# A change to a kernel

A Trainium2 kernel in Tile for eight cores. Each change is traced through the code before it is run; then its result is given, and at the end why.

## The inputs

From the reference program:

~~~python
D_MODEL = 1024
BATCH = 1
SEQ = 1024
DEPTH = 2
CTX_LEN = 256
GRID_W = 64
ROPE_THETA = 10000.0
NORM_EPS = 1e-6
RET_HEADS = 4
RET_DK = 32
RET_DV = 64
RET_CHUNK = 128
RET_WIDTH = RET_HEADS * RET_DV
MLA_HEADS = 8
MLA_Q_RANK = 384
MLA_KV_RANK = 256
MLA_NOPE = 64
MLA_ROPE = 32
MLA_DV = 64
MLA_SCALE = (MLA_NOPE + MLA_ROPE) ** -0.5
ATTN_BLOCK = 128
MLA_WIDTH = MLA_HEADS * MLA_DV
POOL_WINDOWS = (2, 4, 8, 16)
POOL_GROUP = 64
POOL_WIDTH = 4 * POOL_GROUP
MIX_WIDTH = RET_WIDTH + MLA_WIDTH + POOL_WIDTH
IN_SECTIONS = (RET_HEADS * RET_DK, RET_HEADS * RET_DK, RET_WIDTH, RET_WIDTH,
               MLA_Q_RANK, MLA_KV_RANK, MLA_ROPE, POOL_WIDTH)
IN_WIDTH = 2 * RET_HEADS * RET_DK + 2 * RET_WIDTH + MLA_Q_RANK + MLA_KV_RANK + MLA_ROPE + POOL_WIDTH
D_FF = 2816
CONV_WIDTH = 3
kernel_name = 'hybrid_ret_mla_pool_prefix_dit'
~~~

The reference program's inputs, by name, type and shape, before any split over the cores:

~~~text
x: bfloat16 [1, 1024, 1024]
c: bfloat16 [1, 1024]
ctx: bfloat16 [1, 256, 1024]
c_ctx: bfloat16 [1024]
w_mod: bfloat16 [2, 1024, 6144]
b_mod: bfloat16 [2, 6144]
norm1_g: bfloat16 [2, 1024]
w_in: bfloat16 [2, 1024, 1696]
ret_decay_f: bfloat16 [2, 4]
ret_decay_b: bfloat16 [2, 4]
mla_q_norm_g: bfloat16 [2, 384]
w_uq: bfloat16 [2, 384, 768]
mla_kv_norm_g: bfloat16 [2, 256]
w_ukv: bfloat16 [2, 256, 1024]
pool_w: bfloat16 [2, 4, 64, 64]
pool_scale: bfloat16 [2, 256]
w_out: bfloat16 [2, 1024, 1024]
norm2_g: bfloat16 [2, 1024]
w_up: bfloat16 [2, 1024, 5632]
conv_w: bfloat16 [2, 3, 5632]
conv_b: bfloat16 [2, 5632]
w_down: bfloat16 [2, 2816, 1024]
final_norm_g: bfloat16 [1024]
~~~

## The kernel

This version passes the check below. Parts that the changes do not touch are left out, as marked.

~~~python
import numpy as np
import ml_dtypes
import concourse.bass as bass
from concourse import mybir
from concourse.bass import ds
from concourse.libnrt import PhysicalAddress, get_dma_mask_from_physical, logical_to_physical_core_id
BF = mybir.dt.bfloat16
F32 = mybir.dt.float32
ALU = mybir.AluOpType
ACT = mybir.ActivationFunctionType
AX = mybir.AxisListType
GROUPS = [list(range(8))]
R8 = ("core_a", "core_b", "hbm")
P = 128
# ... lines 15 to 18 left out
NT = 160
# ... lines 20 to 43 left out
def _tables():
# ... lines 45 to 47 left out
    qc = np.zeros((P, 8, NT), np.float32)
# ... lines 49 to 55 left out
    for r in range(8):
        sl, sc = slice(128 * r, 128 * r + 128), slice(32 * r, 32 * r + 32)
# ... lines 58 to 60 left out
        hc = np.zeros((8, 16, 4, 32), np.float32)
        if r > 0:
            h[r - 1, 8:] = bl[:, 128 * r - 8:128 * r, sl].transpose(1, 0, 2)
            hc[r - 1, 8:] = bc[:, 32 * r - 8:32 * r, sc].transpose(1, 0, 2)
        if r < 7:
            h[r + 1, :8] = bl[:, 128 * r + 128:128 * r + 136, sl].transpose(1, 0, 2)
            hc[r + 1, :8] = bc[:, 32 * r + 32:32 * r + 40, sc].transpose(1, 0, 2)
        pb[r, :, 512:1024] = h.reshape(P, 512)
        pb[r, :, 1152:1280] = hc.reshape(P, 128)
# ... lines 70 to 107 left out
    cf[:, 547] = np.minimum(t, 31)
    for h in range(4):
        cf[32 * h:32 * h + 32, 548 + h] = 1
    cf[:, 552:556] = cf[:, 548:552] * KS
    return _bf(cb), cf, _bf(pb), pf
def kernel(tc, ins, outs):
    nc = tc.nc
    out = outs[0]
    V, A, G, T, S = nc.vector, nc.scalar, nc.gpsimd, nc.tensor, nc.sync
    cbn, cfn, pbn, pfn = _tables()
    cb_d, cf_d = nc.inline_tensor(cbn, name="cb_tab"), nc.inline_tensor(cfn, name="cf_tab")
    pb_d, pf_d = nc.inline_tensor(pbn, name="pb_tab"), nc.inline_tensor(pfn, name="pf_tab")
    pid = nc.partition_id()
    sb = tc.sbuf_pool(name="sb", bufs=1)
    wp = tc.sbuf_pool(name="wp", bufs=NB)
    ps = tc.tile_pool(name="ps", bufs=8, space=bass.MemoryType.PSUM)
    with sb as sb, wp as wp, ps as ps:
        def after(inst, first, sync=False):
            first = getattr(first, "ins", first)
            kind = mybir.DependencyClass.Sync if sync else mybir.DependencyClass.NoSync
# ... lines 128 to 135 stand in the diff
        st0 = tl([32, 128], BF, "st0")
        S.dma_start(out=st0[0:8, :], in_=ins["c"][0].rearrange("(a f) -> a f", f=128))
        S.dma_start(out=st0[8:16, :], in_=ins["c_ctx"].rearrange("(a f) -> a f", f=128))
        cb = tl([P, 1584], BF, "cb")
        G.dma_start(out=cb[:, 0:128], in_=cb_d[:, 0:128])
        cf = tl([P, 556], F32, "cf")
        G.dma_start(out=cf[:], in_=cf_d[:])
        lgr = tl([P, 2, 2, 4], BF, "lgr")
        for f, nm in enumerate(("ret_decay_f", "ret_decay_b")):
            A.dma_start(out=lgr[:, :, f, :], in_=ins[nm][:, :].partition_broadcast(P))
        wm0 = tl([P, 8, 256], BF, "wm0")
        S.dma_start(out=wm0[:], in_=ins["w_mod"][0].rearrange("(k p) n -> p k n", p=P)[:, :, ds(pid * 256, 256)])
        xin = tl([P, 1024], BF, "xin")
        xcin = tl([32, 1024], BF, "xcin")
        A.dma_start(out=xin[:], in_=ins["x"][0])
        A.dma_start(out=xcin[:], in_=ins["ctx"][0])
        off = {}
        stg = [tl([P, 128], BF, f"stg{i}") for i in range(4)]
        cur = [0]
        def stage(key, ap, per, eng):
            n = ap.shape[0]
# ... lines 157 to 159 left out
            while done < n:
                i, r = divmod(cur[0], P)
                m = min(n - done, P - r)
                d_ = eng.dma_start(out=stg[i][r:r + m, :], in_=ap[done:done + m, :])
                if eng is S:
# ... lines 165 to 186 left out
        def wdma(dst, src):
            i = S.dma_start(out=dst, in_=src)
# ... lines 189 to 193 left out
        def wdma2(dst, src):
            wdma(dst[:, 0:4], src[:, 0:4])
            wdma(dst[:, 4:8], src[:, 4:8])
        def wtile():
            return wp.tile([P, 8, 512], BF, name="w", tag="w", bufs=NB)
# ... lines 199 to 244 left out
        def load_ffn(l):
            w = ins["w_up"][l].rearrange("(k p) (ab n) -> p k ab n", p=P, ab=2)
            ups = []
            for c in range(11):
                t = wp.tile([P, 8, 2, 256], BF, name="w", tag="w", bufs=NB)
# ... lines 250 to 254 left out
            for c in range(6):
                t = wp.tile([P, 4, 1024], BF, name="w", tag="w", bufs=NB)
# ... lines 257 to 262 left out
        ident = cb[:, 0:128]
# ... lines 264 to 274 left out
        pt = pa([P, 16], BF)
        T.transpose(pt[:], st0[0:16, :], ident[0:16, 0:16])
        cr = tl([P, 16], F32, "cr")
        V.tensor_copy(cr[:], pt[:])
# ... lines 279 to 285 left out
        modT = [tl([P, 48, 2], F32, f"modT{l}") for l in range(2)]
        def mod_mm(dst, wt, m0, n):
            pm = pa([P, n, 2])
# ... lines 289 to 292 left out
            V.tensor_copy(dst, pm[:])
# ... lines 294 to 296 left out
        def gather(dst, src, pat, stream=None):
            with tc.collective(replica_groups=GROUPS, shared_outs=[dst], sems=1) as c:
                inc = c.remote_dma_broadcast_einops(dst, src, remote_sem=c.sems[0], repeat=pat)
                gate.append(c.last_trigger)
                c.wait_inc(c.sems[0], inc, acquire=[dst])
        def a2a(dst, src, pat, **kw):
            with tc.collective(replica_groups=GROUPS, shared_outs=[dst], sems=1) as c:
                inc = c.remote_dma_broadcast_einops(dst, src, remote_sem=c.sems[0], rearrange=pat, **kw)
                c.wait_inc(c.sems[0], inc, acquire=[dst])
        gather(mr0[:], ms0[:], "R p m a -> S p R m a")
        xT = tl([P, 8, NT], F32, "xT")
        for k in range(8):
            pt = pa([P, NT], BF)
            T.transpose(pt[:, 0:128], xin[:, 128 * k:128 * k + 128], ident)
            T.transpose(pt[:, 128:160], xcin[:, 128 * k:128 * k + 128], ident[0:32, 0:32])
            (V.tensor_copy if k % 2 else A.copy)(xT[:, k, :], pt[:])
# ... lines 313 to 315 left out
        vT = tl([P, 4, 128], F32, "vT")
        def vec_tile(i):
            n = (126, 128, 128, 120)[i]
            pt = pa([P, 128], BF)
            T.transpose(pt[:, 0:n], stg[i][0:n, :], ident[0:n, 0:n])
            V.tensor_copy(vT[:, i, 0:n], pt[:, 0:n])
        vf = vT[:].rearrange("p a b -> p (a b)")
        def vec(key, n):
            return vf[:, off[key]:off[key] + n]
        vec_tile(0)
        V.tensor_tensor(modT[0][:, 0:16, :], mr0[:].rearrange("p r m a -> p (r m) a"),
# ... lines 327 to 346 left out
        def decay_kd(l, step=2):
            if step != 1:
                kd = tl([P, 4, 4], F32, f"kd{l}")
                for i in range(4):
                    (G if l else V).tensor_scalar(kd[:, i, :], lgh[:, l, i % 2, :], cf[:, 544 + i:545 + i], None, ALU.mult)
                decs[l] = [kd]
            if step:
                A.activation(decs[l][0][:], decs[l][0][:], ACT.Exp)
# ... lines 355 to 364 left out
        def dec_tab(l):
            D, TF, TB, TC, co, rows = decs[l][1:7]
            for dst, r, n in zip((TF, TB, TC), rows, (128, 128, 32)):
                (G if l else V).tensor_tensor(dst[:], r[:, 0:n].unsqueeze(1).to_broadcast([P, 4, n]),
# ... lines 369 to 373 left out
        def dec_e(l, h):
            if h == 0:
                es[l] = sb.tile([P, 2, 4, 128], F32, name="dtmp", tag="W", bufs=1)
            if l:
                if h < 2:
                    G.tensor_tensor(es[l][:, h], cf[:, 128 * h:128 * h + 128].unsqueeze(1).to_broadcast([P, 4, 128]),
                                    lgh[:, l, h, :].unsqueeze(2).to_broadcast([P, 4, 128]), ALU.mult)
                elif h == 2:
                    G.tensor_tensor(es[l][:, 0], es[l][:, 0], es[l][:, 1], ALU.add)
                return
            es0 = es[l][:, 0]
            V.tensor_scalar(es0[:, h, :], cf[:, 0:128], lgh[:, l, 0, h:h + 1], None, ALU.mult)
            V.scalar_tensor_tensor(es0[:, h, :], cf[:, 128:256], lgh[:, l, 1, h:h + 1], es0[:, h, :], ALU.mult, ALU.add)
# ... lines 387 to 390 left out
        hT = tl([P, 8, NT], BF, "hT")
        h2e = tl([P, 8, 164], BF, "h2e")
        K_aug = sb.tile([97, 1280], BF, name="K_aug", tag="xin", bufs=1)
        Q_aug = sb.tile([97, 1280], BF, name="Q_aug", tag="xcin", bufs=1)
# ... lines 395 to 399 left out
        ckv_all = tl([P, 2, 8, NT], BF, "ckv_all")
        kr_all = tl([32, 8, NT], BF, "kr_all")
        ea = tl([P, 2, 256], BF, "ea")
        def rstd_from(dst, psum):
            A.activation(dst, psum, ACT.Ln, bias=epsc[0:dst.shape[0], :])
            A.activation(dst, dst, ACT.Exp, scale=-0.5)
        def warm(n, rhs=None):
            if rhs is None:
                rhs = last_sq[0][:, 0:4, 0:128]
            pw = pa([P, 4, 128])
            for _ in range(n):
                T.matmul(pw[:], lhsT=ident, rhs=rhs, start=True, stop=True)
        last_sq = [None]
        lctp = [None]
        def modnorm(n, a, sh, outap, he=None, keep=0):
            sq = tl([P, 8, NT], BF, "sq")
            last_sq[0] = sq
            for q_ in range(4):
                s_ = slice(2 * q_, 2 * q_ + 2)
                if q_ == 3 or (q_ == 1 and n > 128):
                    V.tensor_tensor(sq[:, s_, 0:n], xT[:, s_, 0:n], xT[:, s_, 0:n], ALU.mult)
                else:
                    i = A.activation(sq[:, s_, 0:n], xT[:, s_, 0:n], ACT.Square)
                    if lctp[0] is not None:
                        after(i, lctp[0])
            lctp[0] = None
            pn = pa([P, NT])
            for k in range(8):
                T.matmul(pn[:, 0:n], lhsT=ones[:, 0, :], rhs=sq[:, k, 0:n], start=(k == 0), stop=(k == 7))
            if keep:
                warm(keep)
            rs = tl([P, NT], F32, "rs")
            rstd_from(rs[:, 0:n], pn[:, 0:n])
            hl = None
            if he is not None:
                for c, cols in enumerate((slice(0, 128, 127), slice(128, 160, 31))):
# ... lines 436 to 443 left out
            def rest(trigger=None):
                xn = sb.tile([P, 8, NT], F32, name="xn", tag="yT", bufs=1)
                for q_ in range(4):
                    s_ = slice(2 * q_, 2 * q_ + 2)
                    i = (G if q_ == 3 and (he is None or n == 128) else V).tensor_tensor(xn[:, s_, 0:n], xT[:, s_, 0:n], rs[:, 0:n].unsqueeze(1).to_broadcast([P, 2, n]), ALU.mult)
                    if hl is not None:
# ... lines 450 to 455 left out
                if n > 128:
                    xcn = sb.tile([P, 8, 32], F32, name="xcn", tag="ctp", bufs=1)
                    for h_ in (slice(0, 4), slice(4, 8)):
                        c_ = xcn[:, h_, :]
                        i = G.tensor_tensor(c_, xn[:, h_, 128:n], a[:, h_, 1:2].to_broadcast([P, 4, n - 128]), ALU.mult)
                        if trigger is not None:
                            after(i, trigger)
                        G.tensor_tensor(outap(h_, 1), c_, sh[:, h_, 1:2].to_broadcast([P, 4, n - 128]), ALU.add)
                return lv, la_
            return rest
        def scale_vec(l, which, key):
            a = tl([P, 8, 2], F32, f"a{which}{l}")
            s0 = 8 if which == 1 else 32
            V.tensor_scalar_add(a[:], modT[l][:, s0:s0 + 8, :], 1.0)
            V.tensor_tensor(a[:], a[:], vec(f"{key}{l}", 8).unsqueeze(2).to_broadcast([P, 8, 2]), ALU.mult)
            return a
        def mixer(l, win, sm, last):
            nq = 128 if last else 160
            wa, wb, wc, wd = win
            wuq, wukv, wpl = sm
            ENG = mybir.EngineType
            Gst = sb.tile([P, 8, 4, 64], BF, name="Gst", tag="wm0", bufs=1)
            cq_all = tl([P, 3, 8, NT], BF, "cq_all")
            shared = [ckv_all[:], kr_all[:], cq_all[:], Gst[:], ea[:]]
# ... lines 480 to 486 stand in the diff
                    T.matmul(po, lhsT=wt[:, k, c0:c0 + m], rhs=hT[:, k, 0:n], start=(k == 0), stop=(k == 7))
            def lat_sum(pt, n, nt, onesi):
                sq = tl([P, 3, NT], BF, "lsq", 2)
                A.activation(sq[:, 0:nt, 0:n], pt[:, 0:nt, 0:n], ACT.Square)
                pn = pa([P, NT])
                def rest(gkey, dst):
                    for k in range(nt):
                        T.matmul(pn[:, 0:n], lhsT=ones[:, onesi, :], rhs=sq[:, k, 0:n], start=(k == 0), stop=(k == nt - 1))
                    rs = tl([P, NT], F32, "lrs", 2)
                    rstd_from(rs[:, 0:n], pn[:, 0:n])
                    gv = vec(gkey, nt)
                    for k in range(nt):
                        V.scalar_tensor_tensor(dst[:, k, 0:n], pt[:, k, 0:n], gv[:, k:k + 1], rs[:, 0:n], ALU.mult, ALU.mult)
                return rest
            ckv, cq, kr = tl([P, 2, NT], BF, "ckv"), tl([P, 3, NT], BF, "cq"), tl([32, NT], BF, "kr")
            qk, vt = tl([P, 256], BF, "qk"), tl([P, 256], BF, "vt")
            cft, kvc = tl([P, 6, 32], BF, "cft"), tl([32, 384], BF, "kvc")
            vc = kvc[:, 128:384]
            qkT = tl([P, 2, NT], BF, "qkT")
# ... lines 506 to 511 left out
            yB = sb.tile([P, 4, NT], BF, name="yB", tag="yT", bufs=1)
            yA = tl([P, 4, NT], BF, "yA")
            gt, ge = tl([P, 2, NT], F32, "gt"), tl([P, 2, NT], F32, "ge")
            qb = tl([P, 3, 4, NT], BF, "qb")
            def keys(lo, hi):
                pn = pa([64, 512])
# ... lines 518 to 521 left out
            def queries(r0, r1, c):
                ts_ = slice(128, 160) if c else slice(0, 128)
                qd = Qcv if c else Qv
                w_ = 32 if c else 128
                pq2 = pa([P, r1 - r0, w_])
# ... lines 527 to 534 left out
            def vals(lo, hi):
                pv = pa([P, 5, 64])
                for i in range(lo, hi):
                    for k in range(2):
                        lw = ckv_all[:, k, i, 0:128] if i < 8 else ccf[:, k, 128 * i - 1024:128 * i - 896]
                        T.matmul(pv[:, i - lo, :], lhsT=lw, rhs=wukv[:, k, 64:128], start=(k == 0), stop=(k == 1))
                A.copy(V_aug[:, lo:hi, 0:64], pv[:])
            gps = [None]
            def gate_in(m):
                if m == 0:
                    gps[0] = pa([P, 2, NT])
                proj(gps[0][:, m, 0:nq], wd, 128 * m, 128, nq)
            def gate_copy():
                A.copy(gt[:, :, 0:nq], gps[0][:, :, 0:nq])
                G.tensor_scalar(ge[:, :, 0:nq], gt[:, :, 0:nq], -80.0, None, ALU.max)
            def gate_exp(func=ACT.Exp):
                A.activation(ge[:, :, 0:nq], ge[:, :, 0:nq], func, scale=-1.0 if func is ACT.Exp else 1.0,
                             bias=onec[:] if func is ACT.Ln else 0.0)
            def gate_out():
                G.tensor_tensor(gt[:, :, 0:nq], gt[:, :, 0:nq], ge[:, :, 0:nq], ALU.mult)
            with tc.manual_schedule(engines={ENG.PE, ENG.DVE, ENG.Activation, ENG.Pool}):
                def row_max(qs_, pieces):
                    nms = tl([P, 4], F32, "nms", 4)
                    nm = tl([P, 1], BF, "nm", 4)
                    def chunk(i, lo, hi):
                        p1 = pb_([P, 512])
                        T.matmul(p1[:, 0:hi - lo], lhsT=Q_aug[0:96, qs_], rhs=K_aug[0:96, lo:hi], start=True, stop=True)
# ... lines 562 to 567 left out
                    def place():
                        pr = pa([P, 128])
                        T.matmul(pr[96:97, :], lhsT=nm[:], rhs=ident, start=True, stop=True, tile_position=(0, 96))
                        A.copy(Q_aug[96:97, qs_], pr[96:97, :])
                    return [lambda i=i, p=p: chunk(i, *p) for i, p in enumerate(pieces)], place
                tiles, cst = {}, {}
                def open_tile(r):
                    tiles[r] = row_max(slice(128 * r, 128 * r + 128), ((0, 512), (512, 1024), (1024, 1280)))
                    return tiles[r][0]
# ... lines 577 to 579 left out
                with tc.collective(replica_groups=GROUPS, shared_outs=shared, sems=3) as cc:
                    def send(dst, src, pat, sem):
                        return cc.remote_dma_broadcast_einops(dst, src, remote_sem=cc.sems[sem], repeat=pat)
                    warm(8 if l == 0 else 6)
# ... lines 584 to 586 left out
                    pk = pa([P, 2, NT])
# ... lines 588 to 590 left out
                    pkr = pa([64, NT])
                    for k in range(8):
                        T.matmul(pkr[:], lhsT=wkr[:, k, :], rhs=hT[:, k, :], start=(k == 0), stop=(k == 7))
                    if l == 0:
                        decay_kd(0)
                    V.tensor_copy(wuq[:, :, 96:112], wuq[:, :, 80:96])
                    V.tensor_copy(wuq[:, :, 112:128], wuq[:, :, 64:80])
                    kt1, kt2 = tl([32, NT], F32, "kt1"), tl([32, NT], F32, "kt2")
# ... lines 599 to 607 left out
                    pq = pa([P, 3, NT])
# ... lines 609 to 618 left out
                    if l == 0:
                        load_mod2()
                        for h in range(4):
                            dec_e(0, h)
# ... lines 623 to 629 left out
                    pl_ = pa([P, 512])
                    for k in range(8):
                        T.matmul(pl_[:], lhsT=hT[:, k, 0:128], rhs=wc[:, k, :], start=(k == 0), stop=(k == 7))
                    m0 = 1 if last else 0
                    pcf = pa([P, 4, 32])
                    for m in range(m0, 4):
                        for k in range(8):
                            T.matmul(pcf[:, m, :], lhsT=wc[:, k, 128 * m:128 * m + 128], rhs=hT[:, k, 128:160], start=(k == 0), stop=(k == 7))
# ... lines 638 to 641 left out
                    cosb = pf[:, 0:16].unsqueeze(1).to_broadcast([P, 16, 16])
                    sinb = pf[:, 16:32].unsqueeze(1).to_broadcast([P, 8, 16])
                    V.tensor_tensor(rt1[:].rearrange("p g b f -> p (g b) f"), src.rearrange("p g b f -> p (g b) f"), cosb, ALU.mult)
                    V.tensor_tensor(rt2[:, :, 0, :], src[:, :, 1, :], sinb, ALU.mult)
                    V.tensor_tensor(rt2[:, :, 1, :], src[:, :, 0, :], sinb, ALU.mult)
                    qkv4 = qk[:].rearrange("p (g b f) -> p g b f", g=8, b=2)
                    V.tensor_tensor(qkv4[:, :, 0, :], rt1[:, :, 0, :], rt2[:, :, 0, :], ALU.subtract)
                    V.tensor_tensor(qkv4[:, :, 1, :], rt1[:, :, 1, :], rt2[:, :, 1, :], ALU.add)
                    A.copy(vt[:], pl_[:, 256:512])
                    A.copy(cft[:, m0:4], pcf[:, m0:4])
                    if not last:
                        A.copy(qkT[:, :, 128:160], pcf[:, 0:2])
                    kd = decs[l][0]
                    kw, kwc = tl([P, 2, 128], BF, "kw"), tl([32, 2, 128], BF, "kwc")
                    for f in range(2):
                        G.tensor_tensor(kw[:, f, :].rearrange("p (h d) -> p h d", h=4), qk[:, 128:256].rearrange("p (h d) -> p h d", h=4),
                                        kd[:, f, :].unsqueeze(2).to_broadcast([P, 4, 32]), ALU.mult)
                    keys(0, 512)
                    keys(512, 1024)
                    keys(1024, 1280)
# ... lines 662 to 679 stand in the diff
                    A.copy(qkT[:, :, 0:128], ptr[:])
                    ptc = pa([32, 5, 128], BF)
                    for m in range(1, nm_):
                        T.transpose(ptc[:, m - 1, :], cft[:, m, :], ident)
                    A.copy(kvc[:].rearrange("p (m f) -> p m f", m=3), ptc[:, 0:3])
                    if not last:
                        A.copy(xc[:].rearrange("p (m f) -> p m f", m=2), ptc[:, 3:5])
# ... lines 687 to 709 stand in the diff
                            hs = slice(32 * h, 32 * h + 32)
                            for f in range(2):
                                T.matmul(pst[hs, 2 * i + f, :], lhsT=kk[:, f, hs], rhs=vv[:, 64 * h:64 * h + 64], start=True, stop=True,
# ... lines 713 to 730 stand in the diff
                    for i, t_ in enumerate((TQ, TF, TB)):
                        G.tensor_tensor(qb[:, i, :, 0:128], qTb, t_[:], ALU.mult)
                    if not last:
                        qTc = qkT[:, 0, 128:160].unsqueeze(1).to_broadcast([P, 4, 32])
                        for i, t_ in enumerate((TQ[:, :, 0:32], TF[:, :, 0:32], TC[:])):
                            G.tensor_tensor(qb[:, i, :, 128:160], qTc, t_, ALU.mult)
                    cc.wait_inc(cc.sems[2], i2, acquire=[Gst[:], ea[:]])
                Ss = AD = ADc = pO = dT = pS = pd = None
                def ret_scores():
                    nonlocal AD, ADc
                    pA = pa([P, 4, 128])
                    T.matmul(pA[:], lhsT=qkT[:, 1, 0:128], rhs=qb[:, 0, :, 0:128], start=True, stop=True)
                    AD = tl([P, 4, 128], BF, "AD")
                    V.tensor_tensor(AD[:], pA[:], D[:], ALU.mult)
                    if not last:
                        pA2 = pa([32, 4, 32])
                        T.matmul(pA2[:], lhsT=qkT[:, 1, 128:160], rhs=qb[:, 0, :, 128:160], start=True, stop=True)
                        ADc = tl([32, 4, 32], BF, "ADc")
                        V.tensor_tensor(ADc[:], pA2[:], D[0:32, :, 0:32], ALU.mult)
                nk = 2 if last else 4
# ... lines 751 to 762 left out
                def ret_prefix(part):
                    nonlocal Ss, pS
                    if part == 0:
                        pS = pa([P, 4, 64])
                        Ss = tl([P, 4, 64], BF, "Ss")
                    o = slice(2, 4) if part == 2 else slice(0, 2)
                    if part < 2 or not last:
                        for r in range(8):
                            T.matmul(pS[:, o, :], lhsT=ident, rhs=W[:, r, 2 * part:2 * part + 2, :], start=(part == 0 and r == 0),
# ... lines 772 to 774 left out
                def ret_sum(heads_):
                    nonlocal pO
                    pO = pa([P, 2, NT])
                    parts = [(h, slice((h % 2) * 64, (h % 2) * 64 + 64), (0, (h % 2) * 64)) for h in range(4)]
                    seq = []
                    for h, o, tp in parts:
                        po, hs = pO[o, h // 2, 0:128], slice(64 * h, 64 * h + 64)
                        seq += [(po, vt[:, hs], AD[:, h, :], tp), (po, Ss[:, 0, :], qb[:, 1, h, 0:128], tp), (po, Ss[:, 1, :], qb[:, 2, h, 0:128], tp)]
                        if not last:
                            po = pO[o, h // 2, 128:160]
                            seq += [(po, Ss[:, 2, :], qb[:, 1, h, 128:160], tp), (po, Ss[:, 3, :], qb[:, 2, h, 128:160], tp)]
                    if not last:
                        for h, o, tp in parts:
                            seq.append((pO[o, h // 2, 128:160], vc[:, 64 * h:64 * h + 64], ADc[:, h, :], tp))
                    halves(seq)
                osq, ors = tl([P, 2, NT], BF, "osq"), tl([P, 2, NT], F32, "ors")
                def ret_sq():
                    A.activation(osq[:, :, 0:nq], pO[:, :, 0:nq], ACT.Square)
                def ret_norm():
                    pn2 = pa([P, 2, NT])
# ... lines 795 to 797 left out
                def ret_out():
                    V.tensor_tensor(ors[:, :, 0:nq], ors[:, :, 0:nq], gt[:, :, 0:nq], ALU.mult)
                    V.tensor_tensor(yB[:, 0:2, 0:nq], pO[:, :, 0:nq], ors[:, :, 0:nq], ALU.mult)
                def pool_in(gs_):
                    nonlocal dT
                    pd = pa([P, 2, NT])
                    parts = [(g, slice((g % 2) * 64, (g % 2) * 64 + 64), (0, (g % 2) * 64), slice(64 * g, 64 * g + 64)) for g in range(4)]
                    seq = []
                    for g, o, tp, gs in parts:
                        seq.append((pd[o, g // 2, 0:128], xp[:, gs], pb[:, 128 * g:128 * g + 128], tp))
                        seq.append((pd[o, g // 2, 0:128], ea[:, 0, gs], pb[:, 512 + 128 * g:640 + 128 * g], tp))
                        if not last:
                            seq.append((pd[o, g // 2, 128:160], ea[:, 1, gs], pb[:, 1152 + 32 * g:1184 + 32 * g], tp))
                    if not last:
                        for g, o, tp, gs in parts:
                            seq.append((pd[o, g // 2, 128:160], xc[:, gs], pb[0:32, 1024 + 32 * g:1056 + 32 * g], tp))
                    halves(seq)
                    dT = tl([P, 2, NT], BF, "dT")
                    A.copy(dT[:, :, 0:nq], pd[:, :, 0:nq])
                def pool_out():
                    py = pa([P, 2, NT])
                    for i in range(2):
                        T.matmul(py[:, i, 0:nq], lhsT=wpl[:, i, :], rhs=dT[:, i, 0:nq], start=True, stop=True)
                    for i in range(2):
                        A.activation(yB[:, 2 + i, 0:nq], py[:, i, 0:nq], ACT.Copy, scale=vec(f"pl{l}", 2)[:, i:i + 1])
# ... lines 823 to 832 stand in the diff
                            pts[kp] = tl([P, 2, 256], BF, "pT", 4)
# ... lines 834 to 840 stand in the diff
                                        kt = 2 * kp + i
                                        T.matmul(pts["pv"][:, qi, :], lhsT=pts[kp][:, i, 128 * qi:128 * qi + 128], rhs=V_aug[:, kt, 0:65],
                                                 start=(kt == 0 and qi == 0), stop=(kt == 9), skip_group_check=True)
                                return
                            for i in range(2):
                                n_ = 2 * kp + i
                                T.matmul(pts["pv"][:], lhsT=V_aug[:, kts[n_], :], rhs=pts[kp][:, i, :],
                                         start=(n_ == 0), stop=(n_ == len(kts) - 1))
                        def recip():
                            pts["rc"] = tl([64, 256], F32, "rc", 2)
                            A.activation(pts["rc"][:], pts["pv"][64:128, :], ACT.Ln)
                            A.activation(pts["rc"][:], pts["rc"][:], ACT.Exp, scale=-1.0)
                        def norm(g):
                            rcl = tl([P, 2], F32, "rcl", 2)
                            V.reciprocal(rcl[:], pts["pv"][:, :, 64])
                            V.tensor_tensor(ysend[:, 2 * g:2 * g + 2, :], pts["pv"][:, :, 0:64], rcl[:].unsqueeze(2).to_broadcast([P, 2, 64]), ALU.mult)
                        def finish():
                            V.tensor_tensor(dst, pts["pv"][0:64, :], pts["rc"][:], ALU.mult)
                        return scores, values, recip, finish, norm
                    def mod_send():
                        return cc.remote_dma_broadcast_einops(mr1[:], ms1[:], remote_sem=cc.sems[2], repeat="R p m a -> S p R m a")
# ... lines 862 to 868 stand in the diff
                        def ctx_send():
                            hc[3]()
                            cst["inc"] = cc.remote_dma_broadcast_einops(ycr[:], ycs[:], remote_sem=cc.sems[1],
                                                                        rearrange="R (a p) S t -> S (R p) a t", sizes={"a": 4})
                    plan, first = {}, {}
                    def at(t, *ops):
                        plan.setdefault(t, []).extend(ops)
                    for j in range(3, 18):
                        t = (j - 3) * 14 // 15
                        first[t] = first.get(t, []) + [chunks[j]]
                        if j % 3 == 2:
                            at(t + 1, tiles[j // 3 + 2][1])
# ... lines 881 to 890 stand in the diff
                    at(12, gate_exp)
                    at(13, gate_out)
                    at(5, lambda: pool_in((0, 1)))
                    at(7, pool_out)
                    for i in range(3):
                        at(8 + i, lambda i=i: ret_prefix(i))
                    if not last:
                        ct = [row_max(slice(1024 + 128 * j, 1152 + 128 * j), ((1024, 1280),)) for j in range(2)]
                        at(10, *ct[0][0], *ct[1][0])
                        at(11, ct[0][1], ct[1][1])
# ... lines 901 to 909 stand in the diff
                            at(13, lambda h=h: dec_e(1, h))
                    wo = wouts[l]
                    op = [None] * 8
                    def out_part(m):
                        if m == 0:
# ... lines 915 to 926 stand in the diff
                            heads[t // 5][0](t % 5)
                        if t >= 2:
                            g = (t - 2) // 5
                            heads[g][1]((t - 2) % 5)
                            if (t - 2) % 5 == 4:
                                heads[g][4](g)
# ... lines 933 to 946 stand in the diff
                        G.tensor_copy(yA[:, :, 128:160], ycr[:])
# ... lines 948 to 954 stand in the diff
                if not last:
                    mod_add(modT[0][:, 16:48, :], mr1, "bm0", 16, 4)
                if l == 0:
                    dec_end(1)
                for m in range(8):
                    for k in range(4):
                        T.matmul(op[m][:, 0:nq], lhsT=wo[0][:, k, 128 * m:128 * m + 128], rhs=yA[:, k, 0:nq], start=False, stop=(k == 3),
                                 skip_group_check=True)
                ctp = tl([P, 8, 32], F32, "ctp")
                for ms in ((0, 1), (2,), (3,), (4,), (5,), (6,), (7,)):
                    for m in ms:
                        V.scalar_tensor_tensor(xT[:, m, 0:128], op[m][:, 0:128], modT[l][:, 16 + m, 0:1], xT[:, m, 0:128], ALU.mult, ALU.add)
                    if not last:
                        for m in ms:
                            lctp[0] = A.activation(ctp[:, m, :], op[m][:, 128:160], ACT.Copy, scale=modT[l][:, 16 + m, 1:2])
                if not last:
                    for m in (0, 4):
                        V.tensor_tensor(xT[:, m:m + 4, 128:160], xT[:, m:m + 4, 128:160], ctp[:, m:m + 4, :], ALU.add)
                if l == 0:
                    mod_rest_mm()
        def layer(l, win, sm, last):
            nq = 128 if last else 160
            mixer(l, win, sm, last)
            a2 = scale_vec(l, 2, "n2")
            he = tl([P, 8, 4], BF, "he")
            norm_rest = modnorm(nq, a2, modT[l][:, 24:32, :], lambda k, c: h2e[:, k, 131:163] if c else h2e[:, k, 1:129], he, 8 if l == 0 else 6)
            with tc.collective(replica_groups=GROUPS, shared_outs=[HB[:]] + ([mr2[:]] if l == 0 else []), sems=2 if l == 0 else 1) as cc:
                i0 = cc.remote_dma_broadcast_einops(HB[:, 1:9], he[:], remote_sem=cc.sems[0], repeat="R p k e -> S p R k e")
                ends = norm_rest(cc.last_trigger)
# ... lines 984 to 987 left out
            if l == 0:
                mod_add(modT[1][:], mr2, "bm1", 0, 6)
            V.tensor_copy(h2e[:, :, 0:1], HB[:, ds(pid, 1), :, 1:2].rearrange("p o k e -> p (o k) e"))
            lastc = V.tensor_copy(h2e[:, :, 129:130], HB[:, ds(pid + 2, 1), :, 0:1].rearrange("p o k e -> p (o k) e"))
            if not last:
                V.tensor_copy(h2e[:, :, 130:131], HB[:, ds(pid, 1), :, 3:4].rearrange("p o k e -> p (o k) e"))
                lastc = V.tensor_copy(h2e[:, :, 163:164], HB[:, ds(pid + 2, 1), :, 2:3].rearrange("p o k e -> p (o k) e"))
            ne_ = 130 if last else 164
            no = ne_ - 2
            after(A.preload_act_table_set("silu_and_others"), ends[1])
            ups, dns = ffns[l]
            act = sb.tile([P, 22, 162], BF, name="act", tag="cq_all", bufs=1)
            cbv = vec(f"cb{l}", 44)
            cwv = [vec(f"cw{3 * l + k}", 44) for k in range(3)]
            for j in range(22):
                wt = ups[j // 2]
                cv = []
                for ab in range(2):
                    pu = (pb_ if (2 * j + ab) % 8 in (2, 5, 7) else pa)([P, 164])
# ... lines 1007 to 1018 left out
            if last:
                pts = [pb_([P, 4, 128], BF) for _ in range(2)]
                pn = pb_([P, 1])
            for m in range(8):
                po = pa([P, 162])
# ... lines 1024 to 1026 left out
                V.scalar_tensor_tensor(xT[:, m, 0:128], po[:, 0:128], modT[l][:, 40 + m, 0:1], xT[:, m, 0:128], ALU.mult, ALU.add)
                if last:
                    if m == 0:
                        ym = sb.tile([P, 8, 128], BF, name="ym", tag="hT", bufs=1)
                        sqm = sb.tile([P, 8, 128], BF, name="sqm", tag="sq", bufs=1)
                    A.activation(ym[:, m, :], xT[:, m, 0:128], ACT.Copy, scale=vec("fn0", 8)[:, m:m + 1])
                    V.tensor_tensor(sqm[:, m, :], xT[:, m, 0:128], xT[:, m, 0:128], ALU.mult)
                else:
                    V.scalar_tensor_tensor(xT[:, m, 128:160], po[:, 130:162], modT[l][:, 40 + m, 1:2], xT[:, m, 128:160], ALU.mult, ALU.add)
            after(A.preload_act_table_set("natural_log_exp_and_others"), lsilu)
            if last:
                for m in range(8):
                    T.transpose(pts[m // 4][:, m % 4, :], ym[:, m, :], ident)
                for m in range(8):
                    T.matmul(pn[:], lhsT=sqm[:, m, :], rhs=ones[:, 0, 0:1], start=(m == 0), stop=(m == 7), skip_group_check=True)
                return pts, pn
# ... lines 1043 to 1061 left out
        def mod_rest_mm():
            pm = pa([P, 6, 2])
# ... lines 1064 to 1068 left out
        def mod_add(dst, src, key, m0, n):
            V.tensor_tensor(dst.rearrange("p (r m) a -> p r m a", r=8), src[:],
                            vec(key, 48)[:, m0:m0 + 8 * n].rearrange("p (r m) -> p r m", r=8).unsqueeze(3).to_broadcast([P, 8, n, 2]), ALU.add)
        layer(0, wins[0], sms[0], False)
        pts, pn = layer(1, wins[1], sms[1], True)
        rs = tl([P, 1], F32, "rsf")
        rstd_from(rs[:], pn[:])
        ob = [sb.tile([P, 512], BF, name=f"ob{i}", tag=("xcin", "xin")[i], bufs=1) for i in range(2)]
        oall = [ffns[1][0][7 + i][:].rearrange("p r a b -> p r (a b)") for i in range(2)]
        A.activation(ob[0][:], pts[0][:].rearrange("p a b -> p (a b)"), ACT.Copy, scale=rs[:, 0:1])
        V.tensor_scalar(ob[1][:], pts[1][:].rearrange("p a b -> p (a b)"), rs[:, 0:1], None, ALU.mult)
        with tc.collective(replica_groups=GROUPS, shared_outs=oall, sems=2) as cc:
            for arm in tc.SwitchCoreId([mybir.EngineType.Pool]):
# ... lines 1082 to 1087 left out
                dst = PhysicalAddress.from_phys(phys(0))
                for i in range(2):
                    cc.remote_dma(oall[i][:, rank, :], ob[i][:], remote_sem=cc.sems[i], pid=dst.pnc, routing_id=dst.rid,
# ... lines 1091 to 1096 left out
~~~

## The check

Each version is built for the chip and then run in the instruction-level simulator with its race detector on. The run must end, and the outputs must be finite and agree with the reference within bounds. A version can fail by a data race, a semaphore race, a deadlock, NaN or inf, wrong values, a read of memory that it has not written, or a refusal by the build. The simulator fills memory that was never written with NaN and refuses most reads of bytes that still belong to an earlier tile. Tile gives a tile its slot at its first write; tiles of one tag take their slots in the order in which the code first writes them, while other ready work may be reordered; a deadlock over slots is found when the kernel is built.

## Change 1, to the kernel above

~~~diff
--- before.py
+++ after.py
@@ -128,8 +128,12 @@
             tc.add_manual_dep(inst.ins, first.name, mybir.DependencyInfo(kind, mybir.DependencyReason.DATA), reason="order")
         def tl(shape, dt, name, bufs=None):
             return sb.tile(shape, dt, name=name, tag=name, bufs=bufs or 1)
-        def pa(shape, dt=F32):
-            return ps.tile(shape, dt, name="pa", tag="a", bufs=5)
+        turn = [0, False]
+        def pa(shape, dt=F32, tag=None):
+            if tag is None:
+                tag = "a" if turn[1] else "asasv"[turn[0] % 5]
+                turn[0] += not turn[1]
+            return ps.tile(shape, dt, name="pa", tag=tag, bufs={"a": 2, "s": 2, "v": 1}[tag])
         def pb_(shape, dt=F32):
             return ps.tile(shape, dt, name="pb_", tag="b", bufs=3)
         A.preload_act_table_set("natural_log_exp_and_others")
@@ -480,7 +484,7 @@
             if l == 0:
                 decay_prelim()
             a1 = scale_vec(l, 1, "n1")
-            ends = modnorm(160, a1, modT[l][:, 0:8, :], lambda k, c: hT[:, k, 128 * c:128 + 32 * c])()
+            ends = modnorm(160, a1, modT[l][:, 0:8, :], lambda k, c: hT[:, k, 128 * c:128 + 32 * c], keep=7 if l else 0)()
             wkr = tl([P, 8, 64], BF, "wkr")
             def proj(po, wt, c0, m, n):
                 for k in range(8):
@@ -662,18 +666,21 @@
                     queries(0, 4, 0)
                     queries(4, 8, 0)
                     run(open_tile(0))
+                    t1 = open_tile(1)
+                    ne = 1 if last else 2
+                    nm_ = 4 if last else 6
                     pp = pa([P, 256])
                     for k in range(8):
                         T.matmul(pp[:], lhsT=hT[:, k, 0:128], rhs=wd[:, k, 256:512], start=(k == 0), stop=(k == 7))
                     A.copy(xp[:], pp[:])
-                    ne = 1 if last else 2
-                    nm_ = 4 if last else 6
                     if not last:
                         pcx = pa([P, 2, 32])
                         for m in range(2):
                             for k in range(8):
                                 T.matmul(pcx[:, m, :], lhsT=wd[:, k, 256 + 128 * m:384 + 128 * m], rhs=hT[:, k, 128:160], start=(k == 0), stop=(k == 7))
                         A.copy(cft[:, 4:6], pcx[:])
+                    t1[0]()
+                    t1[1]()
                     ptr = pa([P, 2, 128], BF)
                     T.transpose(ptr[:, 0, :], qk[:, 0:128], ident)
                     T.transpose(ptr[:, 1, :], qk[:, 128:256], ident)
@@ -687,23 +694,19 @@
                     for f in range(2):
                         G.tensor_tensor(kwc[:, f, :].rearrange("p (h d) -> p h d", h=4), kvc[:, 0:128].rearrange("p (h d) -> p h d", h=4),
                                         kd[0:32, 2 + f, :].unsqueeze(2).to_broadcast([32, 4, 32]), ALU.mult)
-                    t1 = open_tile(1)
-                    t1[0]()
-                    if last:
-                        gate_in(0)
+                    t1[2]()
+                    tiles[0][1]()
+                    vals(0, 5)
+                    chunks = []
+                    for r in range(2, 8):
+                        chunks += open_tile(r)
+                    chunks[0]()
                     pe = pa([16, 2, 256])
                     T.matmul(pe[:, 0, :], lhsT=sel, rhs=xp[:], start=True, stop=True)
                     if not last:
                         T.matmul(pe[:, 1, :], lhsT=selc, rhs=xc[:], start=True, stop=True)
                     A.copy(ed[:, 0:ne], pe[:, 0:ne])
                     i2 = send(ea[:, 0:ne, :], ed[:, 0:ne, :], "R p a f -> S (R p) a f", 2)
-                    t1[1]()
-                    vals(0, 5)
-                    t1[2]()
-                    tiles[0][1]()
-                    if last:
-                        gate_in(1)
-                        gate_copy()
                     pst = pa([P, 4, 64])
                     for i, (kk, vv) in enumerate(((kw, vt), (kwc, vc))):
                         for h in range(4):
@@ -713,18 +716,14 @@
                                          tile_position=(0, 32 * h))
                     A.copy(st[:], pst[:])
                     i2 += send(Gst[:], st[:], "R p a f -> S p R a f", 2)
+                    chunks[1]()
+                    tiles[1][1]()
                     vals(5, 10)
                     if l == 0:
                         gate.append(cc.last_trigger)
                         load_rest()
-                    chunks = []
-                    for r in range(2, 8):
-                        chunks += open_tile(r)
-                    chunks[0]()
-                    chunks[1]()
                     if l == 0:
                         mod_mm(ms1[:], wms[1], 0, 4)
-                    tiles[1][1]()
                     chunks[2]()
                     D, TF, TB, TC, co = decs[l][1:6]
                     qTb = qkT[:, 0, 0:128].unsqueeze(1).to_broadcast([P, 4, 128])
@@ -823,10 +822,11 @@
                 ycr = tl([P, 4, 32], BF, "ycr")
                 ysend, yr = tl([P, 8, 64], BF, "ysend"), tl([P, 8, 64], BF, "yr")
                 with tc.collective(replica_groups=GROUPS, shared_outs=[yr[:]] + ([] if last else [ycr[:]]) + ([] if last or l else [mr1[:]]), sems=1 if last else 3) as cc:
-                    def attend(qs_, kts, dst):
+                    pvt = [None]
+                    def attend(qs_, kts, dst, slot=None):
                         pts = {}
                         def scores(kp):
-                            p2 = pa([P, 2, 256])
+                            p2 = pa([P, 2, 256], tag="s")
                             for i in range(2):
                                 kt = kts[2 * kp + i]
                                 T.matmul(p2[:, i, :], lhsT=K_aug[:, 128 * kt:128 * kt + 128], rhs=Q_aug[:, qs_], start=True, stop=True)
@@ -834,7 +834,12 @@
                             A.activation(pts[kp][:], p2[:], ACT.Exp, scale=SCALE)
                         def values(kp):
                             if kp == 0:
-                                pts["pv"] = pa([P, 256] if dst is not None else [P, 2, 65])
+                                if dst is not None:
+                                    pts["pv"] = pa([P, 256])
+                                elif slot == 0:
+                                    pvt[0] = pa([P, 3, 2, 65], tag="v")
+                                if dst is None:
+                                    pts["pv"] = pvt[0][:, slot % 3]
                             if dst is None:
                                 for i in range(2):
                                     for qi in range(2):
@@ -862,7 +867,8 @@
                     if l == 0:
                         cst["mod"] = mod_send()
                     weigh()
-                    heads = [attend(slice(256 * g, 256 * g + 256), list(range(10)), None) for g in range(4)]
+                    turn[1] = True
+                    heads = [attend(slice(256 * g, 256 * g + 256), list(range(10)), None, g) for g in range(4)]
                     if not last:
                         ycs = tl([64, 8, 32], BF, "ycs")
                         hc = attend(slice(1024, 1280), [8, 9], ycs[:].rearrange("p s t -> p (s t)"))
@@ -881,10 +887,9 @@
                     at(1, tiles[2][1])
                     if not last:
                         at(1, lambda: queries(0, 8, 1))
-                    if not last:
-                        at(1, lambda: gate_in(0))
-                        at(2, lambda: gate_in(1))
-                        at(3, gate_copy)
+                    at(1, lambda: gate_in(0))
+                    at(2, lambda: gate_in(1))
+                    at(3, gate_copy)
                     at(4, ret_scores)
                     at(10, gate_exp)
                     at(11, lambda: gate_exp(ACT.Ln))
@@ -901,9 +906,9 @@
                         at(13, lambda: hc[0](0))
                         at(15, lambda: hc[1](0), hc[2])
                         at(16, ctx_send)
-                    at(12, lambda: ret_sum((0, 1)), ret_sq)
-                    at(14, ret_norm)
-                    at(16, ret_out)
+                    at(14, lambda: ret_sum((0, 1)), ret_sq)
+                    at(15, ret_norm)
+                    at(17, ret_out)
                     if l == 0:
                         at(13, lambda: decay_kd(1, 0))
                         for h in range(4):
@@ -915,12 +920,12 @@
                             b_ = pb_([P, 2, NT])
                             op[0], op[1] = b_[:, 0, :], b_[:, 1, :]
                         elif m > 1:
-                            op[m] = (pb_ if m < 4 else pa)([P, NT])
+                            op[m] = pb_([P, NT]) if m < 4 else pa([P, NT], tag="as"[m % 2])
                         for n_, k in enumerate((6, 7, 4, 5)):
                             T.matmul(op[m][:, 0:nq], lhsT=wo[1][:, k - 4, 128 * m:128 * m + 128], rhs=yB[:, k - 4, 0:nq],
                                      start=(n_ == 0 and m != 1), stop=False, skip_group_check=True)
                     for m in range(4):
-                        at(18 + m if m else 17, lambda m=m: out_part(m))
+                        at(18 + m if m else 18, lambda m=m: out_part(m))
                     for t in range(22):
                         run(first.get(t, []))
                         if t < 20:
@@ -933,14 +938,20 @@
                         run(plan.get(t, []))
                     i0 = cc.remote_dma_broadcast_einops(yr[:], ysend[:], remote_sem=cc.sems[0], rearrange="R p S f -> S p R f")
                     if l == 0:
-                        for i in range(1, 4):
-                            vec_tile(i)
                         decay_kd(1, 1)
                         dec_rows(1)
                         dec_tab(1)
                     for m in range(4, 8):
                         out_part(m)
-                    warm(4)
+                    if l == 0:
+                        pt = pa([P, 3, 128], BF, tag="v")
+                        for i in range(1, 4):
+                            T.transpose(pt[:, i - 1, :], stg[i][:], ident)
+                        V.tensor_copy(vT[:, 1:4, :], pt[:])
+                    pw = pa([P, 4, 128], tag="v")
+                    for _ in range(2 if l == 0 else 4):
+                        T.matmul(pw[:], lhsT=ident, rhs=last_sq[0][:, 0:4, 0:128], start=True, stop=True)
+                    turn[1] = False
                     if not last:
                         cc.wait_inc(cc.sems[2], cst["mod"], acquire=[mr1[:]])
                         cc.wait_inc(cc.sems[1], cst["inc"], acquire=[ycr[:]])
@@ -948,7 +959,7 @@
                     cc.wait_inc(cc.sems[0], i0, acquire=[yr[:]])
                 yr2 = tl([P, 4, 8, 16], BF, "yr2")
                 V.tensor_copy(yr2[:], yr[:].rearrange("p r (a f) -> p a r f", a=4))
-                ptm = pa([P, 4, 128], BF)
+                ptm = pa([P, 4, 128], BF, tag="v")
                 for a_ in range(4):
                     T.transpose(ptm[:, a_, :], yr2[:, a_].rearrange("p r f -> p (r f)"), ident)
                 V.tensor_copy(yA[:, :, 0:128], ptm[:])
~~~

### Trace

1. The hunks in order.
 - Helper: `pa` changes from tag "a" with `bufs=5` to tags "a" (2), "s" (2) and "v" (1), with `turn` choosing; "b" keeps 3.
 - `modnorm(..., keep=7 if l else 0)`: extra warm matmuls in one PSUM tile.
 - Prefix: `open_tile(1)` moves ahead of `pp`; `t1[0]`, `t1[1]` and `t1[2]`, the places, `vals` and chunks move; early `gate_in` for the last layer is removed.
 - `attend`: new `slot` and `pvt`; scores use tag "s"; the four heads share one "v" tile `[P, 3, 2, 65]`.
 - `turn[1] = True` before the heads.
 - Plan: `gate_in` and `gate_copy` at 1 to 3 for both layers; `ret_sum` 12→14, `ret_norm` 14→15, `ret_out` 16→17; `out_part(0)` 17→18; `op[4..7]` on tags "a" and "s".
 - Tail: `vec_tile(1..3)` becomes one "v" tile with three full transposes; warm goes to "v"; `turn[1] = False`; `ptm` on "v".

2. PSUM space. 2 + 2 + 1 + 3 = 8 slots, one bank each. The Trainium skill (PSUM) gives 8 banks of 2 KiB per partition. The new `[P, 3, 2, 65]` F32 tile is 390 × 4 = 1560 bytes, and the `[P, 3, 128]` BF tile is 768 bytes. Both fit a bank.

3. Rotation. With `turn[1]` False, calls 0..4 take a, s, a, s, v, then repeat, so every tag is reused at a distance that fits its buffer count: five consecutive tiles occupy five banks. A middle trip (call 7) is "a" and, if both "a" slots are still held (calls 2 and 5), waits until one of those two tiles is released. This resembles the old five-slot ring.

4. Do the heads overwrite each other in one bank? Head 0 allocates `pvt[0]`; heads 1 and 2 use indices 1 and 2; head 3 uses `3 % 3 = 0`. `start=(kt == 0 and qi == 0)` clears the bits of the whole bank, not its data. Head g+1 starts at t = 5(g+1)+2, after head g's last values at t = 5g+6, so no other group in that bank is open. For qi = 1 the bits are clear and its first matmul overwrites. Head 3 reuses region 0 after `norm(0)` at t = 6; its first write is at t = 17. Column ranges 0, 1 and 2 are otherwise disjoint, and Tile orders two engines on one bank. The data survive.

5. Live "a" tiles while `turn[1]` is True, two slots. At t = 1, `queries(0, 8, 1)` takes `pq2`, the place takes `pr`, and `gps` lives until `gate_copy` at t = 3. `ret_scores` at 4, pooling at 5 and 7, and `pS` over 8 to 10 each leave one slot for short-lived tiles. For j = 17 the chunk lies at t = 14·14//15 = 13, so the last place is at 14.

6. Times 14 to 17 in layer 0 need more care.
 - t = 14: `ret_sum` writes `pO = pa([P, 2, NT])`. Its last reader is `ret_out` on V, `V.tensor_tensor(yB[:, 0:2, 0:nq], pO...)`, now at 17. One "a" slot is held over 14..17.
 - t = 15, in plan order: `at(15, lambda: hc[1](0), hc[2])` stands before `at(15, ret_norm)`. For `hc`, `dst is not None`, so `pts["pv"] = pa([P, 256])` takes the second "a" slot. Its readers are `recip` on A at 15 and `finish` on V, `V.tensor_tensor(dst, pts["pv"][0:64, :], pts["rc"][:], ALU.mult)`. `finish` is `hc[3]`, called in `ctx_send` at 16.
 - t = 15, next: `ret_norm` opens `pn2 = pa([P, 2, NT])`, a third "a" tile with both slots live.

7. Can `pn2` simply wait? It needs `finish` (t = 16) or `ret_out` (t = 17) to be done. `ret_out` uses `ors`, which `ret_norm` appears to produce from `pn2` (the body is partly left out), so that release probably lies behind `pn2` itself. The other release is `finish`, on V at t = 16. What precedes it on V? At t = 16, (16 − 2) % 5 = 4, so the loop calls `heads[2][4](2)`, which is `norm(2)`, before `run(plan.get(t, []))`. `norm(2)` runs `V.reciprocal(rcl[:], pts["pv"][:, :, 64])`, which needs the values matmuls of kp = 4 at t = 16. Those are on T, after the `pn2` matmul of t = 15.

8. The chain therefore closes: T at `pn2` waits for V `finish`; V `finish` stands behind V `norm(2)`; V `norm(2)` waits for T values at t = 16; those stand behind T `pn2`. This rests on T and V keeping the written order, which is what `tc.manual_schedule(engines={ENG.PE, ENG.DVE, ENG.Activation, ENG.Pool})` requests by its name; its definition is not printed. The earlier placement had five slots and did not need this release. Layer 1 has no `hc` and escapes, but layer 0 comes first.

9. Could another tag serve `pn2`? With `turn[1]` True and no tag argument, `tag = "a"` always; "s" goes only to scores and `op`. `turn[1] = False` comes after the loop. No escape there.

10. Tail transposes. `vec_tile` read `stg[i][0:n, :]` with n = 120 for i = 3. The new line is `T.transpose(pt[:, i - 1, :], stg[i][:], ident)` with all 128 rows. Who writes rows 120..127 of `stg[3]`? The printed `stage` writes only `stg[i][r:r + m, :]`; part of the staging code is left out, so a fill cannot be excluded. On the printed lines those eight rows are unwritten, so the simulator would meet never-written bytes. This is a second fault, likely but met only in a run.

11. Moved reads. `ed` is still produced after `xp` and `xc`; `tiles[0][1]()` follows the three chunks of `tiles[0]`, and `tiles[1][1]()` follows `t1[2]`. `chunks` is defined before `chunks[0]()`. `gate_copy` at 3 precedes `gate_exp` at 10. `ret_out` at 17 precedes `out_part(0)` at 18, which reads `yB`. These close.

12. `op[4..7]` take tags a, s, a, s (m % 2 picks "a" for even m). After the loop `pO` is released, and the scores tiles are read by Exp at earlier times. `pt`, `pw` and `ptm` pass through the one "v" slot in sequence, after `norm(3)` at t = 21. No cycle there.

13. Weighing: the three live "a" tiles in two slots at t = 15 of layer 0 form a cycle across T and V, found when the kernel is built. The unwritten rows of `stg[3]` would show only in a run and rank second. The forecast is a deadlock over PSUM slots.

Verdict before the run: it deadlocks (chance of passing: 6 in 100).

### Result

The version deadlocked.

~~~text
concourse.bass_interp.DeadlockException: Deadlock detected!
Tile pa_1245 (needed by I-1246, InstMatmult from kernel.py::795) is waiting for a slot of tag 'a' of pool 'ps' (bufs=2); all of that tag's slots are held by pa_1204, pa_1239.
Tile w_757 (needed by I-758, InstDMACopy from kernel.py::192) is waiting for a slot of tag 'w' (without tag= or offset=, a tile's tag is its name) of pool 'wp' (bufs=10); all of that tag's slots are held by w_465, w_466, w_715, w_716, w_727, w_732, w_737, w_742, w_747, w_752.
If the tiles on a line above must be live at the same time, raise bufs= for their tag or give some of them another tag.
Core 0, ins I-761, InstDMACopy from kernel.py::192 deadlocked waiting for instruction I-758, InstDMACopy from kernel.py::192 to complete in instruction I-761
Core 0, ins I-763, InstDMACopy from kernel.py::192 deadlocked waiting for instruction I-759, InstDMACopy from kernel.py::192 to complete in instruction I-763
Core 0, ins I-768, InstDMACopy from kernel.py::192 deadlocked waiting for instruction I-764, InstDMACopy from concourse/ker
~~~

## Trying a fix

Steps 6 to 8 found it: `pa_1245` is likely `pn2`, needed by matmul I-1246; `pa_1204` and `pa_1239` are likely `pO` and the `hc` sum. `w_757` likely stalls behind it; the message is cut. `pn2` needs an "s" slot, freed by Exp. Step 10's rows are mended too.

~~~diff
--- before.py
+++ after.py
@@ -791,5 +791,5 @@
                     A.activation(osq[:, :, 0:nq], pO[:, :, 0:nq], ACT.Square)
                 def ret_norm():
-                    pn2 = pa([P, 2, NT])
+                    pn2 = pa([P, 2, NT], tag="s" if turn[1] else None)
                     for i in range(2):
                         T.matmul(pn2[:, i, 0:nq], lhsT=blk64, rhs=osq[:, i, 0:nq], start=True, stop=True)
@@ -947,6 +947,7 @@
                         pt = pa([P, 3, 128], BF, tag="v")
                         for i in range(1, 4):
-                            T.transpose(pt[:, i - 1, :], stg[i][:], ident)
-                        V.tensor_copy(vT[:, 1:4, :], pt[:])
+                            n = 120 if i == 3 else 128
+                            T.transpose(pt[:, i - 1, 0:n], stg[i][0:n, :], ident[0:n, 0:n])
+                        V.tensor_copy(vf[:, 128:504], pt[:].rearrange("p a b -> p (a b)")[:, 0:376])
                     pw = pa([P, 4, 128], tag="v")
                     for _ in range(2 if l == 0 else 4):
~~~

At t = 15 the older "s" tile is released by an Exp issued earlier, so `pn2` no longer waits for `finish`. Only `pO` and the `hc` sum then hold "a". The next scores wait for the reader of `pn2`, likely the Ln on the Activation engine. The total stays 8 banks. The tail reads 128 + 128 + 120 = 376 written columns. A later slot cycle in left-out code remains the main risk, a modest one. Chance of passing: 82 in 100.

The patched version passed the check.

The tile named in the message is `pn2` for certain: by the patch's first hunk header, line 795 is the matmul in `ret_norm`. That the two holders are `pO` and the `hc` sum is read from the code. The run confirms the two hunks together, not on a chip and neither hunk alone. The patch cures the slot cycle and keeps the change; one score buffer is lent out. "`pn2` needs an "s" slot" overstates: writing `hc`'s `finish` before `ret_norm` at t = 15 would, by the code, also release an "a" slot in time. "The next scores wait for the reader of `pn2`" is false: those of t = 16 take the slot of t = 15's scores; those of t = 17 wait. The Ln reader is a guess at left-out lines.

## Why change 1 failed

A tile waits until a slot of its tag is released, as the message states. In a schedule kept in written order, the release must not stand behind the waiting instruction, directly or through another engine. Before the change, `bufs=5` protected these lines, together with `ret_norm` at 14, before `hc`'s values at 15. With "s", `pn2` waits for an Exp written earlier, a release that does not depend on `pn2`.

On a chip. The build stops while the instructions are being ordered, so no program exists and nothing reaches a chip.

The trace in hindsight. The forecast was right. Step 7 decided it, finding the V-to-T chain behind step 6's three live tiles.

Step 5 is false on one count: "`ret_scores` at 4 ... each leave one slot". In layer 0 it opens `pA` and `pA2`, two "a" tiles, so both slots may be in use; V reads `pA` in the line before `pA2`, so no cycle results.

Step 7 used the left-out `ret_norm` body for the release by `ret_out`, but did not need it: `ret_out` also stands behind `norm(2)` on V. Step 8 rested on the meaning of `manual_schedule`. Step 10's second fault, rows 120 to 127 of `stg[3]`, was never met in a run, and staging lines are left out. The patched version no longer reads those rows, so its pass does not show whether they were a fault.

To carry over. When a shared PSUM tag is split into smaller ones in a manually ordered schedule, list the tiles of each tag live at every step, and check that no release stands behind the instruction that waits for it, on its own engine or through another. A release written earlier is safe; one written later on another engine is safe only if nothing it waits for, or stands behind on its engine, depends on the waiting instruction.
